# Matmul order and group flags of the wide channel-major projection, and its use for the layer-B queries

A Trainium2 kernel in Tile, reviewed for correctness before it was run.

## The reference

~~~python
import jax, jax.numpy as jnp
from jax import lax
import numpy as np
D_MODEL = 2048
BATCH = 1
SEQ = 256
DEPTH = 2
N_A_LAYERS = DEPTH // 2
N_B_LAYERS = DEPTH - N_A_LAYERS
SSD_EXPAND = 2
SSD_D_INNER = SSD_EXPAND * D_MODEL
SSD_HEAD_DIM = 64
SSD_N_HEADS = SSD_D_INNER // SSD_HEAD_DIM
SSD_N_GROUPS = 8
SSD_HEADS_PER_GROUP = SSD_N_HEADS // SSD_N_GROUPS
SSD_D_STATE = 128
SSD_CONV_W = 4
SSD_CHUNK = 256
SSD_BC_DIM = SSD_N_GROUPS * SSD_D_STATE
SSD_CONV_DIM = SSD_D_INNER + 2 * SSD_BC_DIM
SSD_IN_DIM = SSD_D_INNER + SSD_CONV_DIM + SSD_N_HEADS
DIL_PATTERNS = ((128, 1), (512, 4), (2048, 16))
DIL_N_GROUPS = len(DIL_PATTERNS)
DIL_HEADS = 8
DIL_HEAD_DIM = 128
DIL_Q_WIDTH = DIL_N_GROUPS * DIL_HEADS * DIL_HEAD_DIM
DIL_OUT_WIDTH = DIL_HEADS * DIL_HEAD_DIM
DIL_IN_DIM = DIL_Q_WIDTH + DIL_OUT_WIDTH
DIL_KV_DIM = 2 * DIL_Q_WIDTH
DIL_BLOCK = 128
DEEPNORM_ALPHA = (2 * DEPTH) ** 0.25
DEEPNORM_BETA = (8 * DEPTH) ** -0.25
LN_EPS = 1e-5
RMS_EPS = 1e-5
kernel_name = "hybrid_yoco_ssd_dilated_alibi_deepnorm"
def _layer_norm(x, g, b):
    xf = x.astype(jnp.float32)
    mu = jnp.mean(xf, -1, keepdims=True)
    var = jnp.mean(jnp.square(xf - mu), -1, keepdims=True)
    return ((xf - mu) * lax.rsqrt(var + LN_EPS)).astype(x.dtype) * g + b
def _adaln(c, w, b):
    mod = jax.nn.silu(c) @ w + b
    shift, scale, gate = jnp.split(mod, 3, axis=-1)
    return shift[:, None, :], scale[:, None, :], gate[:, None, :]
def _causal_depthwise_conv(x, w, b):
    y = lax.conv_general_dilated(
        x, w[:, None, :], window_strides=(1,), padding=[(SSD_CONV_W - 1, 0)],
        dimension_numbers=("NWC", "WIO", "NWC"), feature_group_count=x.shape[-1])
    return y + b
def _ssd_chunked(xdt, dtA, Bm, Cm):
    f32 = jnp.float32
    bsz, L = xdt.shape[:2]
    G, K, P, N = SSD_N_GROUPS, SSD_HEADS_PER_GROUP, SSD_HEAD_DIM, SSD_D_STATE
    Lp = -(-L // SSD_CHUNK) * SSD_CHUNK
    nc = Lp // SSD_CHUNK
    def chunks(a):
        a = jnp.pad(a, [(0, 0), (0, Lp - L)] + [(0, 0)] * (a.ndim - 2))
        a = a.reshape((bsz, nc, SSD_CHUNK) + a.shape[2:])
        return jnp.moveaxis(a, 1, 0)
    xs = chunks(xdt.reshape(bsz, L, G, K, P).astype(f32))
    As = chunks(dtA.reshape(bsz, L, G, K).astype(f32))
    Bs = chunks(Bm.astype(f32))
    Cs = chunks(Cm.astype(f32))
    causal = jnp.tril(jnp.ones((SSD_CHUNK, SSD_CHUNK), bool))[None, :, :, None, None]
    def step(state, inp):
        xc, ac, bc, cc = inp
        acum = jnp.cumsum(ac, axis=1)
        seg = acum[:, :, None] - acum[:, None, :]
        decay = jnp.exp(jnp.where(causal, seg, -jnp.inf))
        cb = jnp.einsum("blgn,bsgn->blsg", cc, bc)
        y_diag = jnp.einsum("blsgk,bsgkp->blgkp", cb[..., None] * decay, xc)
        y_off = jnp.einsum("blgn,bgkpn->blgkp", cc, state) * jnp.exp(acum)[..., None]
        tail = jnp.exp(acum[:, -1:] - acum)
        new_state = (state * jnp.exp(acum[:, -1])[..., None, None]
                     + jnp.einsum("bsgn,bsgkp->bgkpn", bc, xc * tail[..., None]))
        return new_state, y_diag + y_off
    state0 = jnp.zeros((bsz, G, K, P, N), f32)
    _, ys = lax.scan(step, state0, (xs, As, Bs, Cs))
    ys = jnp.moveaxis(ys, 0, 1).reshape(bsz, Lp, SSD_N_HEADS * P)
    return ys[:, :L]
def _ssd_mixer(h, in_w, conv_w, conv_b, dt_bias, A_log, D_skip, norm_g, out_w):
    bsz, L, _ = h.shape
    proj = h @ in_w
    z, xBC, dt = jnp.split(proj, [SSD_D_INNER, SSD_D_INNER + SSD_CONV_DIM], axis=-1)
    xBC = jax.nn.silu(_causal_depthwise_conv(xBC, conv_w, conv_b))
    xs, Bm, Cm = jnp.split(xBC, [SSD_D_INNER, SSD_D_INNER + SSD_BC_DIM], axis=-1)
    xs = xs.reshape(bsz, L, SSD_N_HEADS, SSD_HEAD_DIM)
    Bm = Bm.reshape(bsz, L, SSD_N_GROUPS, SSD_D_STATE)
    Cm = Cm.reshape(bsz, L, SSD_N_GROUPS, SSD_D_STATE)
    dt = jax.nn.softplus((dt + dt_bias).astype(jnp.float32))
    A = -jnp.exp(A_log.astype(jnp.float32))
    y = _ssd_chunked(xs * dt[..., None], dt * A, Bm, Cm)
    y = y + (xs * D_skip[:, None]).reshape(bsz, L, SSD_D_INNER)
    y = y * jax.nn.silu(z.astype(jnp.float32))
    yg = y.reshape(bsz, L, SSD_N_GROUPS, -1)
    yg = yg * lax.rsqrt(jnp.mean(jnp.square(yg), -1, keepdims=True) + RMS_EPS)
    y = yg.reshape(bsz, L, SSD_D_INNER).astype(h.dtype) * norm_g
    return y @ out_w
def _alibi_slopes():
    n = DIL_N_GROUPS * DIL_HEADS
    s = 2.0 ** (-8.0 * np.arange(1, n + 1) / n)
    return jnp.asarray(s.reshape(DIL_N_GROUPS, DIL_HEADS), dtype=jnp.float32)
def _dilated_window_attention(q, k, v, window, dilation, slopes):
    f32 = jnp.float32
    bsz, L, H, E = q.shape
    span = window // dilation
    M = -(-L // (dilation * DIL_BLOCK)) * DIL_BLOCK
    nb = M // DIL_BLOCK
    pad = M * dilation - L
    def to_blocks(a):
        a = jnp.pad(a, [(0, 0), (0, pad), (0, 0), (0, 0)])
        a = a.reshape(bsz, M, dilation, H, E).transpose(0, 2, 1, 3, 4)
        return a.reshape(bsz, dilation, nb, DIL_BLOCK, H, E)
    def with_prev(a):
        prev = jnp.pad(a[:, :, :-1], [(0, 0), (0, 0), (1, 0), (0, 0), (0, 0), (0, 0)])
        return jnp.concatenate([prev, a], axis=3)
    qb = to_blocks(q)
    kb = with_prev(to_blocks(k))
    vb = with_prev(to_blocks(v))
    s = jnp.einsum("brnqhe,brnkhe->brnhqk", qb, kb,
                   preferred_element_type=f32) * (E ** -0.5)
    qi = jnp.arange(DIL_BLOCK)[:, None]
    kj = jnp.arange(2 * DIL_BLOCK)[None, :]
    delta = qi + DIL_BLOCK - kj
    valid = (delta >= 0) & (delta <= span)
    first = (jnp.arange(nb) == 0)[:, None, None]
    valid = valid[None] & ~(first & (kj < DIL_BLOCK)[None])
    alibi = -slopes[:, None, None] * (delta * dilation).astype(f32)[None]
    s = jnp.where(valid[None, None, :, None], s + alibi[None, None, None], -jnp.inf)
    m = jnp.max(s, -1, keepdims=True)
    p = jnp.exp(s - m)
    den = jnp.sum(p, -1)
    o = jnp.einsum("brnhqk,brnkhe->brnqhe", p, vb.astype(f32))
    o = o / jnp.moveaxis(den, 3, 4)[..., None]
    lse = jnp.moveaxis(m[..., 0] + jnp.log(den), 3, 4)
    def from_blocks(a):
        a = a.reshape((bsz, dilation, M) + a.shape[4:])
        a = jnp.moveaxis(a, 1, 2).reshape((bsz, M * dilation) + a.shape[3:])
        return a[:, :L]
    return from_blocks(o), from_blocks(lse)
def _shared_kv(x, kv_w):
    bsz, L, _ = x.shape
    k, v = jnp.split(x @ kv_w, 2, axis=-1)
    shp = (bsz, L, DIL_N_GROUPS, DIL_HEADS, DIL_HEAD_DIM)
    return k.reshape(shp), v.reshape(shp)
def _dilated_mixer(h, k_sh, v_sh, in_w, out_w):
    bsz, L, _ = h.shape
    q, z = jnp.split(h @ in_w, [DIL_Q_WIDTH], axis=-1)
    q = q.reshape(bsz, L, DIL_N_GROUPS, DIL_HEADS, DIL_HEAD_DIM)
    slopes = _alibi_slopes()
    outs, lses = [], []
    for g, (window, dilation) in enumerate(DIL_PATTERNS):
        o, lse = _dilated_window_attention(q[:, :, g], k_sh[:, :, g], v_sh[:, :, g],
                                           window, dilation, slopes[g])
        outs.append(o)
        lses.append(lse)
    o = jnp.stack(outs, 2)
    wts = jax.nn.softmax(jnp.stack(lses, 2), axis=2)
    o = jnp.einsum("blghe,blgh->blhe", o, wts).reshape(bsz, L, DIL_OUT_WIDTH)
    o = o.astype(h.dtype) * jax.nn.silu(z)
    return o @ out_w
def setup_inputs(seed: int = 0) -> dict:
    key = jax.random.key(seed)
    ks = jax.random.split(key, 20)
    f32 = jnp.float32
    nA, nB, D = N_A_LAYERS, N_B_LAYERS, D_MODEL
    nrm = lambda k, shp, sc: jax.random.normal(k, shp, f32) * sc
    dt0 = jnp.exp(jax.random.uniform(ks[8], (nA, SSD_N_HEADS), f32,
                                     np.log(1e-3), np.log(1e-1)))
    return {
        "x": nrm(ks[0], (BATCH, SEQ, D), 1.0),
        "c": nrm(ks[1], (BATCH, D), 1.0),
        "ada_w": nrm(ks[2], (DEPTH, D, 3 * D), 0.1 * D ** -0.5),
        "ada_b": nrm(ks[3], (DEPTH, 3 * D), 0.01),
        "ln_g": 1.0 + nrm(ks[4], (DEPTH, D), 0.01),
        "ln_b": nrm(ks[5], (DEPTH, D), 0.01),
        "a_in_w": nrm(ks[6], (nA, D, SSD_IN_DIM), D ** -0.5),
        "a_conv_w": nrm(ks[7], (nA, SSD_CONV_W, SSD_CONV_DIM), SSD_CONV_W ** -0.5),
        "a_conv_b": nrm(ks[9], (nA, SSD_CONV_DIM), 0.01),
        "a_dt_bias": dt0 + jnp.log(-jnp.expm1(-dt0)),
        "a_A_log": jnp.log(jax.random.uniform(ks[10], (nA, SSD_N_HEADS), f32, 1.0, 16.0)),
        "a_D": 1.0 + nrm(ks[11], (nA, SSD_N_HEADS), 0.01),
        "a_norm_g": 1.0 + nrm(ks[12], (nA, SSD_D_INNER), 0.01),
        "a_out_w": nrm(ks[13], (nA, SSD_D_INNER, D), DEEPNORM_BETA * SSD_D_INNER ** -0.5),
        "kv_w": nrm(ks[14], (D, DIL_KV_DIM), D ** -0.5),
        "b_in_w": nrm(ks[15], (nB, D, DIL_IN_DIM), D ** -0.5),
        "b_out_w": nrm(ks[16], (nB, DIL_OUT_WIDTH, D), DEEPNORM_BETA * DIL_OUT_WIDTH ** -0.5),
    }
def reference(x, c, ada_w, ada_b, ln_g, ln_b, a_in_w, a_conv_w, a_conv_b, a_dt_bias,
              a_A_log, a_D, a_norm_g, a_out_w, kv_w, b_in_w, b_out_w):
    k_sh, v_sh = None, None
    for layer in range(DEPTH):
        shift, scale, gate = _adaln(c, ada_w[layer], ada_b[layer])
        h = x * (1.0 + scale) + shift
        if layer < N_A_LAYERS:
            i = layer
            y = _ssd_mixer(h, a_in_w[i], a_conv_w[i], a_conv_b[i], a_dt_bias[i],
                           a_A_log[i], a_D[i], a_norm_g[i], a_out_w[i])
        else:
            i = layer - N_A_LAYERS
            y = _dilated_mixer(h, k_sh, v_sh, b_in_w[i], b_out_w[i])
        x = _layer_norm(DEEPNORM_ALPHA * x + (1.0 + gate) * y, ln_g[layer], ln_b[layer])
        if layer == N_A_LAYERS - 1:
            k_sh, v_sh = _shared_kv(x, kv_w)
    return x
_drawn_inputs = setup_inputs
def setup_inputs(seed=0):
    import zlib
    import numpy as np
    out = dict(_drawn_inputs(seed))
    spreads = {}
    factors = {'ada_b': 6.572, 'ln_g': 4.032, 'ln_b': 3.886, 'a_conv_b': 8.0, 'a_D': 8.0, 'a_norm_g': 8.0}
    for name, (base, spread) in spreads.items():
        noise = np.random.default_rng([zlib.crc32(name.encode()), seed]).standard_normal(out[name].shape)
        drawn = base * np.exp(spread * noise) if base else spread * noise
        out[name] = __import__('jax').numpy.asarray(drawn.astype(out[name].dtype))
    for name, factor in factors.items():
        out[name] = (out[name] * factor).astype(out[name].dtype)
    return out
~~~

## The kernel before

This version read memory that it had not written, or went out of bounds:

~~~text
RuntimeError: Attempt to read data for psum tensor acc_9376 (id: 215) accessed memory that's potentially conflicting with
  - acc_8968 (line 171, id: 210)
~~~

Parts that the change does not touch are left out, as marked.

~~~python
from contextlib import ExitStack
import numpy as np
import concourse.bass as bass
import concourse.tile as tile
from concourse import mybir
from concourse._compat import with_exitstack
F32 = mybir.dt.float32
F32R = mybir.dt.float32r
I32 = mybir.dt.int32
AF = mybir.ActivationFunctionType
ALU = mybir.AluOpType
AX = mybir.AxisListType
PSUM = bass.MemoryType.PSUM
DRAM = bass.MemoryType.DRAM
P = 128
L = 256
D = 2048
KT = D // P
DI = 4096
G = 8
HPG = 8
NH = 64
H = 8
NG = 3
ALPHA = 4.0 ** 0.25
EPS = 1e-5
SCALE = 128.0 ** -0.5
NEG = -1.0e30
SLOPES = [2.0 ** (-8.0 * n / 24.0) for n in range(1, 25)]
_SIZES = [("adab", 2 * 3 * 16), ("convw", 48 * 4), ("convb", 48), ("normg", 32),
# ... lines 31 to 35 left out
NPAR = _o
CI, CT, CM, NCONST = 0, 128, 256, 384
CD, CG, NBIAS = 0, 384, 384 + 384 + 256
@with_exitstack
def trunk(ctx, tc, xT, x, c, par, cst, bias, lnrow, ada, wdt, win, wxs, wout, wk, wv, wbin, wbout, out):
    nc = tc.nc
    V, S, T, PO = nc.vector, nc.scalar, nc.tensor, nc.gpsimd
    cons = ctx.enter_context(tc.tile_pool(name="cons", bufs=1))
    wp = ctx.enter_context(tc.tile_pool(name="wp", bufs=3))
    act = ctx.enter_context(tc.tile_pool(name="act", bufs=1))
    sm = ctx.enter_context(tc.tile_pool(name="sm", bufs=2))
    dr = ctx.enter_context(tc.tile_pool(name="dr", bufs=2, space=DRAM))
    mm = ctx.enter_context(tc.tile_pool(name="mm", bufs=4, space=PSUM))
# ... lines 49 to 52 left out
    cb_ = cons.tile([P, D], F32, name="cb_")
    NB = OFF["adab"][1]
    adab_ = cons.tile([P, NB], F32, name="adab")
    prm = cons.tile([P, NPAR - NB], F32, name="prm")
    crow = prm[:48, :P + KT]
    nc.scalar.dma_start(crow, c)
    cc = cons.tile([P, NCONST], F32, name="cc")
# ... lines 60 to 65 left out
    cons.tile([P, 32], F32, name="pad")
    SHORT, LONG = (16, 16), (0, 0)
    PLACES = ((0, 0), (32, 32), (48, 48), (8, 8), (16, 48), (48, 16), (0, 32), (32, 0), (0, 16), (16, 0), (24, 24), (16, 32))
    def rows(t, b):
        return t.rearrange("(j r) n -> r j n", r=2)[b]
    def load_piece(src):
        raw = wp.tile([P, 1024], F32, name="raw", bufs=6)
        nc.sync.dma_start(raw, src)
        return raw
    def halves_at(off):
        return [wp.tile([P, 1088], F32R, name=n, bufs=4)[:, o:o + 1024] for n, o in zip(("whi", "wlo"), off)]
    def split(raw, into=None, after=None, off=(0, 0)):
        hi, lo = into or halves_at(off)
        copied.append(S.activation(hi, raw, AF.Copy))
        with tc.issue_after(after) if after is not None else ExitStack():
            latest.append(V.tensor_tensor(lo, raw, hi.bitcast(F32), op=ALU.subtract))
        return hi.rearrange("p (k n) -> p k n", k=2), lo.rearrange("p (k n) -> p k n", k=2)
    jobs, latest, copied, pin = [], [], [], [None]
    upcoming, ready, owed = [], [], []
    def settle():
        while owed:
            with tc.issue_after(copied[-1].ins), tc.issue_after(latest[-1].ins):
                owed.pop(0)()
    def first_or(src, q, off=(0, 0)):
        return ready.pop() if ready else split(load_piece(src[q]), off=off)
    def begin_next():
        if upcoming:
            src, q, off = upcoming.pop(0)
            ready.append(split(load_piece(src[q]), off=off))
    def behind_next():
        stack = ExitStack()
        if ready:
            stack.enter_context(tc.issue_after(copied[-1].ins))
            stack.enter_context(tc.issue_after(latest[-1].ins))
        return stack
    def background(n, every=1):
        state[0] += n
        while state[0] >= every and jobs:
            state[0] -= every
            jobs.pop(0)()
    state = [0]
    def cm_piece(src, q, ps, ahi, alo, k0=0, k1=KT, w=None, after=None, ks=(0, 1)):
        hi, lo = w or split(load_piece(src[q]), after=after, off=SHORT)
        for k in ks:
            kt = 2 * q + k
            for n in range(4):
                o = ps[n // 2][:, n % 2, :]
                c_ = slice(n * P, n * P + P)
                first = kt == k0 and n % 2 == 0
                T.matmul(o, hi[:, k, c_], ahi[:, kt, :], start=first, stop=False, skip_group_check=True)
                T.matmul(o, hi[:, k, c_], alo[:, kt, :], start=False, stop=False, skip_group_check=True)
                T.matmul(o, lo[:, k, c_], ahi[:, kt, :], start=False, stop=kt == k1 - 1, skip_group_check=True)
    def acc_pair(pool=None):
        return [(pool or mm).tile([P, 2, L], F32, name="acc") for _ in range(2)]
    def cm_quad(src, ahi, alo, rate=(0, 1), k0=0, off=SHORT):
        ps = acc_pair()
        for q in range(k0 // 2, KT // 2):
            w = first_or(src, q, off)
            if q == KT // 2 - 1:
                begin_next()
            cm_piece(src, q, ps, ahi, alo, k0=k0, w=w)
            background(*rate)
        return ps
    def cm_wide(src, dst, rate=(0, 1), moving=None, later=False, off=SHORT, turn=(0, 1, 2, 3)):
        both, high = moving or (lambda kt: xp[:, kt], lambda kt: xhi[:, kt, :])
        ps = acc_pair()
        for q in range(KT // 4):
            w = first_or(src, q, off)
            if q == 1:
                settle()
            if q == KT // 4 - 1:
                begin_next()
            hi, lo = (t.rearrange("p k n -> p (k n)").rearrange("p (k n) -> p k n", k=4) for t in w)
            for k in range(4):
                kt = 4 * q + k
                for i in turn:
                    n, half = i % 2, (hi, lo)[i // 2][:, k, i % 2 * P:i % 2 * P + P]
                    T.matmul(ps[n] if i < 2 else ps[n][:, 0, :], half, (both if i < 2 else high)(kt),
                             start=kt == 0 and i < 2, stop=kt == KT - 1 and i > 1, skip_group_check=True)
            background(*rate)
        def put():
            for n in range(2):
                S.activation(dst[:, n, :], ps[n][:, 1, :], AF.Copy)
                V.tensor_tensor(dst[:, n, :], ps[n][:, 0, :], dst[:, n, :], op=ALU.add)
        if later:
            owed.append(put)
        else:
            with behind_next():
                put()
    def tiles(ps):
        return [ps[n // 2][:, n % 2, :] for n in range(4)]
    def tm_piece(src, q, ps, ahi, alo, k0=0, k1=KT, w=None):
        tm_mults(q, w or split(load_piece(src[q])), ps, ahi, alo, k0, k1, range(2))
    def tm_mults(q, w, ps, ahi, alo, k0, k1, blocks, cols=slice(0, 512)):
        hi, lo = (t[:, :, cols] for t in w)
        for k in range(2):
            kt = 2 * q + k
            for b in blocks:
                h_, l_ = ahi(kt)[:, b * P:b * P + P], alo(kt)[:, b * P:b * P + P]
                o, part = ps[b][:, cols], cols != slice(0, 512)
                T.matmul(o, h_, hi[:, k, :], start=kt == k0, stop=False, skip_group_check=part)
                T.matmul(o, h_, lo[:, k, :], start=False, stop=False, skip_group_check=part)
                end = T.matmul(o, l_, hi[:, k, :], start=False, stop=kt == k1 - 1, skip_group_check=part)
        return end
    def tm_pair():
        return [mm.tile([P, 512], F32, name="acc") for _ in range(2)]
    def tm_chunk(src, ahi, alo, nk=KT, rate=(0, 1), k0=0, pre=None, split_end=0):
        ps = tm_pair()
        n = nk // 2 - split_end
        for q in range(k0 // 2, n):
            if pre:
                pre(q)
            w = first_or(src, q)
            if q == 1:
                settle()
            if q == nk // 2 - 1:
                begin_next()
            tm_piece(src, q, ps, ahi, alo, k0, nk, w=w)
            background(*rate)
        held = [(q, split(load_piece(src[q]))) for q in range(n, nk // 2)]
        for b in range(2):
            for q, w in held:
                tm_mults(q, w, ps, ahi, alo, k0, nk, (b,))
        return ps
    def split_act(dst_hi, dst_lo, val, hi_engine=None):
        S.activation(dst_hi, val, AF.Copy)
        return V.tensor_tensor(dst_lo, val, dst_hi.bitcast(F32), op=ALU.subtract)
    magic = cons.tile([P, 2], I32, name="magic")
    V.memset(magic, 0x5F3759DF)
    def rsqrt(v, tag):
        y = sm.tile(list(v.shape), F32, name=tag + "y")
        sh = sm.tile(list(v.shape), I32, name=tag + "s")
        V.tensor_scalar(sh, v.bitcast(I32), 1, None, op0=ALU.logical_shift_right)
        V.tensor_tensor(y.bitcast(I32), magic[:, :v.shape[1]], sh, op=ALU.subtract)
        t = sm.tile(list(v.shape), F32, name=tag + "t")
        for _ in range(3):
            V.tensor_tensor(t, y, y, op=ALU.mult)
            V.scalar_tensor_tensor(t, t, -0.5, v, op0=ALU.mult, op1=ALU.mult)
            V.scalar_tensor_tensor(y, t, 1.5, y, op0=ALU.add, op1=ALU.mult)
        return y
    def rsqrt1(v, tag):
        y = sm.tile([P, 1], F32, name=tag + "y", bufs=1)
        t = sm.tile([P, 1], F32, name=tag + "t", bufs=1)
        V.tensor_scalar(y.bitcast(I32), v.bitcast(I32), -0.5, float(0x5F3759DF - (1 << 22) - (1 << 31)),
                        op0=ALU.mult, op1=ALU.add)
        for _ in range(3):
            V.scalar_tensor_tensor(t, y, v, y, op0=ALU.mult, op1=ALU.mult)
            V.scalar_tensor_tensor(y, t, -1.5, y, op0=ALU.add, op1=ALU.mult)
        return y
    KIND = ("shift", "scale", "gate")
    mod = [cons.tile([P, KT, 3], F32, name=f"mod{i}") for i in range(2)]
    gated = [dr.tile([D], F32, name=f"gated{i}", bufs=1) for i in range(2)]
# ... lines 218 to 222 left out
    def ada_load(pool, layer, kind, ct):
        raw = pool.tile([P, D], F32, name="araw", bufs=2)
# ... lines 225 to 234 left out
    def gate_out(layer):
        ada_bias(layer, slice(0, KT), slice(2, 3))
        pt = aux.tile([P, 512], F32, name="aux")[:KT, :P]
        T.transpose(pt, mod[layer][:, :, 2], ident)
        row = sm.tile([KT, P], F32, name="row", bufs=1)
# ... lines 240 to 252 left out
    hp = act.tile([P, 2, KT, L], F32R, name="actT")
    hhi, hlo = hp[:, 0], hp[:, 1]
    slots = ctx.enter_context(tc.tile_pool(name="slots", bufs=1))
    with ExitStack() as cA:
        pa = cA.enter_context(tc.tile_pool(name="pa", bufs=1))
        pxs = cA.enter_context(tc.tile_pool(name="pxs", bufs=2))
        y = [slots.tile([P, 2, 512], F32, name=f"s{g}") for g in range(G)]
        def as_cm(t):
            return t.rearrange("p b n -> p (b n)").rearrange("p (i l) -> p i l", i=4)
        dtT = pa.tile([P, 2, NH], F32, name="dtT")
        vv = pa.tile([P, 128], F32, name="vv")
        cumT = pa.tile([P, 2, NH], F32, name="cumT")
        dec = pa.tile([P, 2, NH], F32, name="dec")
        cumd = dr.tile([64, L], F32, name="cumd", bufs=1)
        with ExitStack() as cS:
            wp1 = cS.enter_context(tc.tile_pool(name="wp1", bufs=2))
            p0 = cS.enter_context(tc.tile_pool(name="p0", bufs=2))
            szt = [p0.tile([P, 2, 512], F32, name="sz") for _ in range(2)]
# ... lines 271 to 275 left out
            def conv(ps, ct, dst):
                w = pv("convw")[:, 4 * ct:4 * ct + 4]
                acc = p0.tile([P, L], F32, name="cacc", bufs=3)
# ... lines 279 to 284 left out
            def bc_conv(g, t):
                for i in range(2):
                    bc[g + i] = p0.tile([P, 2, L], F32, name="bcm", bufs=3)
                    conv(t[2 * i], 32 + g + i, bc[g + i][:, 0, :])
                    conv(t[2 * i + 1], 40 + g + i, bc[g + i][:, 1, :])
            def xs_conv(g, t):
                xs[g] = pxs.tile([P, 4, L], F32, name="xs")
# ... lines 292 to 297 left out
            def xs_wide(g):
                xs[g] = pxs.tile([P, 4, L], F32, name="xs")
# ... lines 300 to 305 left out
            def product(kind, g, pre=None):
                if kind == "xs" and g > 1:
                    return xs_wide(g)
                src, k0, part = begun.get((kind, g), (None, 0, None))
                if src is None:
                    src = win[{"bc": g // 2, "xs": 4 + g, "z": 6 + g}[kind]]
                if kind == "z":
                    ps = tm_chunk(src, hh_, hl_, rate=R, k0=k0, pre=pre)
                    if g not in sz:
                        sz[g] = p0.tile([P, 2, 512], F32, name="sz")
# ... lines 316 to 333 left out
            with ExitStack() as c0:
                pe = c0.enter_context(tc.tile_pool(name="pe", bufs=2))
                full = pe.tile([P, P], F32, name="ones", bufs=1)
                V.memset(full, 1.0)
                def warm(n, at, after=None):
                    for _ in range(n):
                        with tc.issue_after(after.ins) if after is not None else ExitStack():
                            after = T.matmul(at[:, 0, :P], full, full, start=True, stop=True)
                    return after
                at = mm.tile([P, 2, L], F32, name="acc")
                last = warm(6, at)
                crow2 = pe.tile([48, P + KT], F32R, name="crow", bufs=1)
                V.tensor_copy(crow2, crow)
                V.tensor_tensor(crow2[32:, :P], crow[32:, :P], crow2[32:, :P].bitcast(F32), op=ALU.subtract)
                with tc.tile_pool(name="ec", bufs=4, space=PSUM) as ec:
                    for n in range(4):
                        cps = ec.tile([P, 512], F32, name="cps")
                        for j in range(4):
                            with tc.issue_after(last.ins):
                                last = T.matmul(cps[:, j * P:j * P + P],
                                                crow2[:, P + 4 * n + j:P + 4 * n + j + 1].to_broadcast([48, P]),
                                                crow2[:, :P], start=True, stop=True)
                        S.activation(cb_[:, 512 * n:512 * n + 512], cps, AF.Silu)
                    last = warm(14, at, last)
                ex = c0.enter_context(tc.tile_pool(name="ex", bufs=4, space=PSUM))
# ... lines 359 to 365 left out
                def fetch_x(kt):
                    xts[kt // 2] = pe.tile([P, 2, L], F32, name="xt")
                    (nc.sync if kt else nc.scalar).dma_start(xts[kt // 2], xT[:, kt:kt + 2, :])
                def h_step():
                    _, kind, kt = cols[h_step.i]
                    raw = raws[h_step.i]
                    h_step.i += 1
                    if kind == "scale" and kt % 2 == 0 and 0 < kt < KT - 2:
                        fetch_x(kt + 2)
                    if not kt and kind == "scale":
                        part0 = mod[0][:, 0, 2:3]
                        V.scalar_tensor_tensor(raw[:, :D // 2], raw[:, :D // 2], 1.0, cb_[:, :D // 2], op0=ALU.mult,
# ... lines 378 to 390 left out
                    if kind == "shift":
# ... lines 392 to 395 left out
                        t = pe.tile([P, L], F32, name="htmp")
# ... lines 397 to 426 left out
                def begin_piece(i):
                    pieces.append(wp.tile([P, 1024], F32, name="raw", bufs=6))
# ... lines 429 to 432 left out
                def plain(i, after):
# ... lines 434 to 437 left out
                    for n in range(4):
                        with tc.issue_after(after.ins):
                            after = T.matmul(pss[k][n // 2][:, n % 2, :], pieces[i][:, n * P:n * P + P], plain.t,
                                             start=n % 2 == 0, stop=False, skip_group_check=True)
                    return after
                def high_half(i):
# ... lines 444 to 490 left out
                def dt_piece(q, raw):
                    if q == 0:
                        pss["dt"] = mm.tile([P, 2, L], F32, name="acc")[:, 0, :]
# ... lines 494 to 502 left out
                    row = pe.tile([64, L], F32, name="dtrow", bufs=1)
                    S.activation(row, pd[:64], AF.Identity, bias=pv("dtb")[:64])
                    pt = mm.tile([P, 2, L], F32, name="acc")[:, 0, :128]
# ... lines 506 to 516 left out
                for i, (k, q, ends) in enumerate(order):
# ... lines 518 to 524 left out
                    for j in (i, i + 1):
                        if j < len(order) and j not in halves and order[j][0] != "dt":
                            with tc.issue_after(highs[j // 2 - 1]) if j in (7, 9) else ExitStack():
                                halves[j] = split(pieces[j], after=dots[0] if j == 5 else None,
# ... lines 529 to 534 left out
                    z = str(k)[0] == "z"
                    if k in part and k not in begin:
                        begin[k] = 2 * q
                        pss[k] = tm_pair() if z else acc_pair()
# ... lines 539 to 547 left out
                    while h_step.i < min(len(cols), (4, 4, 5, 6, 6, 7, 8, 8)[i] if i < 8 else 4 + (i + 1) * 4 // 7):
                        h_step()
                    while late and h_step.i % 4 == 0:
                        late.pop()()
                while ended:
# ... lines 553 to 555 left out
            aux = cS.enter_context(tc.tile_pool(name="aux", bufs=2, space=PSUM, reuse_waits="tile"))
            aux2 = cS.enter_context(tc.tile_pool(name="aux2", bufs=2, space=PSUM, reuse_waits="tile"))
            px = pe = cS.enter_context(tc.tile_pool(name="px", bufs=2, reuse_waits="tile"))
            R = (1, 10)
            BC = {2: (32, 32), 4: (48, 48), 6: (32, 48)}
            scratch = wp1.tile([P, D], F32, name="araw")
# ... lines 562 to 577 left out
            pc = aux.tile([P, 512], F32, name="aux")[:, :192].rearrange("p (b h) -> p b h", b=3)
            T.matmul(pc[:, 0:2, :], tri, aT, start=True, stop=True)
            T.matmul(pc[:, 2, :], ones, aT[:, 0, :], start=True, stop=True)
            V.tensor_copy(cumT, pc[:, 0:2, :])
            V.tensor_tensor(dec[:, 0, :], pc[:, 2, :], cumT[:, 0, :], op=ALU.subtract)
# ... lines 583 to 585 left out
            pr = aux.tile([P, 512], F32, name="aux")[:64, :L]
# ... lines 587 to 590 left out
            def stage1(g):
                pcb = aux.tile([P, 512], F32, name="aux")[:, :384].rearrange("p (a n) -> p a n", a=3)
                bm, cm_ = bc[g][:, 0, :], bc[g][:, 1, :]
                T.matmul(pcb[:, 0:3:2, :], bm[:, 0:P], cm_, start=True, stop=True)
                T.matmul(pcb[:, 1, :], bm[:, P:L], cm_[:, P:L], start=True, stop=True)
                cb = px.tile([P, 3, P], F32, name="cb")
                V.tensor_tensor(cb[:, 0:2, :], pcb[:, 0:2, :], tri[:, None, :].to_broadcast([P, 2, P]), op=ALU.mult)
                V.tensor_copy(cb[:, 2, :], pcb[:, 2, :])
                segs = []
                for w in range(2):
                    h0 = g * HPG + 4 * w
                    cbc = px.tile([P, 4, 2, P], F32, name="cbc")
                    nc.sync.dma_start(cbc, bass.AP(tensor=cumd.tensor, offset=cumd.offset + h0 * L,
                                                   ap=[[0, P], [L, 4], [P, 2], [1, P]]))
                    seg = px.tile([P, 4, 2, P], F32, name="seg")
# ... lines 606 to 614 left out
                xd = px.tile([P, 2, 512], F32, name="xd", bufs=1)
                for b in range(2):
                    px_ = aux.tile([P, 512], F32, name="aux")
# ... lines 618 to 626 left out
                    if b == 0:
                        xo = px.tile([P, 512], F32, name="xo", bufs=1)
# ... lines 629 to 633 left out
            def stage2(g, segs, xd, cb, xo):
                ss = sm.tile([P, 2], F32, name="ss")
                po = aux.tile([P, 512], F32, name="aux")
                T.matmul(po, cb[:, 2, :], xo, start=True, stop=True)
                V.tensor_tensor(xo.rearrange("p (h e) -> p h e", h=HPG), po.rearrange("p (h e) -> p h e", h=HPG),
                                dec[:, 1, g * HPG:(g + 1) * HPG, None].to_broadcast([P, HPG, 64]), op=ALU.mult)
                V.tensor_tensor(y[g][:, 1, :], xo, y[g][:, 1, :], op=ALU.add)
                for b in range(2):
                    py = aux2.tile([P, 512], F32, name="py")
                    for hh in range(HPG):
                        e_ = slice(64 * hh, 64 * hh + 64)
                        for t_ in (slice(0, 64), slice(64, 128)):
                            T.matmul(py[t_, e_], segs[hh // 4][:, hh % 4, b, t_], xd[:, b, e_], start=True, stop=True)
                    V.tensor_tensor(y[g][:, b, :], py, y[g][:, b, :], op=ALU.add)
                    V.tensor_tensor(y[g][:, b, :], y[g][:, b, :], sz[g][:, b, :], op=ALU.mult)
                    S.activation(py, y[g][:, b, :], AF.Square, accum_out=ss[:, b:b + 1])
                ms = sm.tile([P, 2], F32, name="ms")
# ... lines 651 to 655 left out
            def firsts(kind, g):
                if kind == "xs" and g > 1:
                    return [(wxs[2 * g - 4 + w], 0, PLACES[2 * g - 4 + w]) for w in range(2)]
                src, k0, _ = begun.get((kind, g), (None, 0, None))
# ... lines 660 to 685 left out
            def y_tiles(g):
                for i in range(4):
                    ct = 4 * g + i
                    if i % 2 == 0:
                        pt = aux.tile([P, 512], F32, name="aux").rearrange("p (i l) -> p i l", i=2)
# ... lines 691 to 702 left out
            def last_product(q):
                last_scores(q)
                if q == 5:
                    y_first.extend(pxs.tile([P, 4, L], F32R, name="xs") for _ in range(2))
# ... lines 707 to 710 left out
        aux = ctx.enter_context(tc.tile_pool(name="auxb", bufs=2, space=PSUM, reuse_waits="tile"))
        pn = cA.enter_context(tc.tile_pool(name="pn", bufs=1, reuse_waits="tile"))
        yp = act.tile([P, 2, KT, L], F32R, name="actT")
        yhi = [yp[:, 0], yp[:, 1]]
        ylo = {g: pn.tile([P, 4, L], F32R, name=f"ylo{g}") for g in (1, 2, 3, 4, 7, 5, 6)}
        def y_ahead(q):
            if q % 2 == 0 and q // 2 + 1 < G:
                y_tiles(q // 2 + 1)
        pu = ctx.enter_context(tc.tile_pool(name="pu", bufs=1, side="right"))
        u = [pu.tile([P, D], F32, name=f"u{b}") for b in range(2)]
        st = [sm.tile([P, 5, 6], F32, name=f"st{b}", bufs=1) for b in range(2)]
# ... lines 722 to 726 left out
        def moments(b, k, diag=None):
            mv = sm.tile([P, 2], F32, name=f"e{b}mv", bufs=1)
# ... lines 729 to 731 left out
            ve = sm.tile([P, 1], F32, name=f"e{b}ve", bufs=1)
            V.tensor_scalar(ve, mv[:, 1:2], EPS, 0.5, op0=ALU.add, op1=ALU.mult)
            r = rsqrt1(ve, f"e{b}")
            nb = sm.tile([P, 1], F32, name=f"e{b}nb", bufs=1)
# ... lines 736 to 740 left out
        def normalise(b, c0_, c1_):
            (r, nb), cs_ = norm[b], slice(c0_, c1_)
            if c1_ <= 256 if b == 0 and c0_ < 512 else b == 0 or c1_ <= 512:
                S.activation(u[b][:, cs_], u[b][:, cs_], AF.Identity, bias=nb, scale=r)
            else:
                V.tensor_scalar(u[b][:, cs_], u[b][:, cs_], r, nb, op0=ALU.mult, op1=ALU.add)
        def first_weights(q):
            if q % 3 == 2 and q < 12:
                i = q // 3
                into = [slots.tile([P, 1024], F32R, name=f"s{2 * i + j}") for j in range(2)]
# ... lines 751 to 754 left out
        for n in range(4):
# ... lines 756 to 765 left out
            if n in (0, 3):
                spare = (slots.tile([P, 1024], F32, name="s0") if n == 0 else
                         pn.tile([P, D], F32, name="araw", bufs=2))
            gt = spare[:, 0:512]
            bcast(gt, gated[0], 512 * n)
            for b in range(2):
                xr = pn.tile([P, 512], F32, name="xr") if b else spare[:, 512:1024]
# ... lines 773 to 778 left out
    xp = act.tile([P, KT, 2, L], F32R, name="actT")
    xhi, xlo = xp[:, :, 0, :], xp[:, :, 1, :]
    pb = ctx.enter_context(tc.tile_pool(name="pb", bufs=1))
    hx, lx = (lambda kt: xhi[:, kt, :]), (lambda kt: xlo[:, kt, :])
    def x_tile(kt, blocks=(0, 1)):
        c_ = slice(P * blocks[0], P * blocks[-1] + P)
        pt = aux.tile([P, 512], F32, name="aux")[:, :L]
        for b in blocks:
            T.transpose(pt[:, b * P:b * P + P], u[b][:, kt * P:kt * P + P], ident)
        t = pl.tile([P, L], F32, name="xtmp")
# ... lines 789 to 792 left out
    def x_quad(b):
        pt = aux.tile([P, 512], F32, name="aux").rearrange("p (k n) -> p k n", k=4)
        t = pl.tile([P, 4, P], F32, name="xq", bufs=1)
# ... lines 796 to 808 left out
    def place(i, shape):
        return slots.tile(shape, F32, name=f"s{i}") if i < 8 else pb.tile(shape, F32, name=f"b{i}")
    def evict_v(hq, g, ps):
        vt[hq, g] = place(3 * hq + g if hq == 0 else 9 + g, [P, 2, 512])
        with behind_next():
            for b in range(2):
                S.activation(vt[hq, g][:, b, :], ps[b], AF.Copy)
    with ExitStack() as cL:
        pl = cL.enter_context(tc.tile_pool(name="pl", bufs=3))
        vps = [tm_pair(), tm_pair()]
        def high(i, b):
            for k in range(2):
                kt = 2 * (i // 2) + k
                for w in first_v[i]:
                    T.matmul(vps[i % 2][b], hx(kt)[:, b * P:b * P + P], w[:, k, :], start=kt == 0 and w is first_v[i][0],
                             stop=False)
        def low(i, b):
# ... lines 826 to 846 left out
            low(i, 1)
        for q in range(2, KT // 2):
            if q < KT // 2 - 1:
                x_tile(2 * q + 2)
                x_tile(2 * q + 3)
            for j in range(2):
                with tc.issue_after(end.ins):
                    w = split(load_piece(wv[2 * j][q]), after=tile4.ins if q == 2 else None)
                tm_mults(q, w, vps[j], hx, lx, 0, KT, range(2))
        for g in range(2):
            evict_v(0, g, vps[g])
        R = (1, 2)
        pin[0] = latest[-1].ins
        with tc.issue_after(tile4.ins):
            state[0] = 0
            queue(pl, cols1[11:])
            jobs.append(lambda: gate_out(1))
            upcoming.extend((wk[2 * (2 * g + hq) + w], 0, PLACES[6 * hq + 2 * g + w])
                            for hq in range(2) for g in range(NG) for w in range(2))
            upcoming.extend((wv[1 + 2 * g], 0, LONG) for g in range(NG))
            evict_v(0, 2, tm_chunk(wv[4], hx, lx, rate=R))
            for hq in range(2):
                for g in range(NG):
                    kv[hq, g] = place(3 + 3 * hq + g, [P, 4, L])
                    for w in range(2):
                        cm_wide(wk[2 * (2 * g + hq) + w], kv[hq, g][:, 2 * w:2 * w + 2, :], rate=R, later=True,
                                off=PLACES[6 * hq + 2 * g + w])
            for g in range(NG):
                evict_v(1, g, tm_chunk(wv[1 + 2 * g], hx, lx, rate=R))
            drain()
            late = latest[-1].ins
        ada_bias(1, slice(0, KT), slice(0, 2))
        for kt in range(KT):
            t = pl.tile([P, L], F32, name="htmp")
            S.activation(t, xhi[:, kt, :].bitcast(F32), AF.Identity, bias=shift(1, kt), scale=scale(1, kt))
            V.scalar_tensor_tensor(t, xlo[:, kt, :].bitcast(F32), scale(1, kt), t, op0=ALU.mult, op1=ALU.add)
            split_act(xhi[:, kt, :], xlo[:, kt, :], t)
    cQ = ctx.enter_context(ExitStack())
    pc2 = cQ.enter_context(tc.tile_pool(name="pc2", bufs=2))
    aux2 = ctx.enter_context(tc.tile_pool(name="aux3", bufs=2, space=PSUM))
    bs = pc2.tile([P, NBIAS], F32, name="bs", bufs=1)
    nc.sync.dma_start(bs, bias)
    dmat = bs[:, CD:CD + 384]
    gmask = bs[:, CG:CG + 640]
    R = (0, 1)
    def fetch(n):
        if n % 2 == 0:
            t = pc2.tile([P, 1024], F32, name="pT", bufs=1)
            lnr[n] = [t[:, 512 * j:512 * j + 512] for j in range(2)]
        else:
            lnr[n] = [pc2.tile([P, 512], F32, name=f"sc{j}", bufs=1) for j in range(2)]
        for j in range(2):
            bcast(lnr[n][j], lnrow, j * D + 512 * n)
    def weigh(n, b, i):
        if b == 1 and i == 0 and n < 3:
            fetch(n + 1)
        cs_ = slice(512 * n, 512 * n + 512)
        with tc.issue_after(late):
            V.tensor_tensor(u[b][:, cs_], u[b][:, cs_], lnr[n][i], op=(ALU.mult, ALU.add)[i])
    lnr = {}
    state[0] = 0
    jobs.append(lambda: fetch(0))
    jobs.extend(lambda n=n, b=b, i=i: weigh(n, b, i) for n in range(4) for i in range(2) for b in range(2))
    def queries(hq):
        qq = [pc2.tile([P, 4, L], F32, name=f"q{g}") for g in range(NG)]
        upcoming.extend([(wbin[2 * (2 * g + hq) + w], 0, SHORT) for g in range(NG) for w in range(2)][1:])
        for g in range(NG):
            for w in range(2):
                cm_wide(wbin[2 * (2 * g + hq) + w], qq[g][:, 2 * w:2 * w + 2, :], rate=(1, 1),
                        later=(g, w) != (NG - 1, 1), turn=(0, 1, 3, 2) if hq else (0, 2, 3, 1))
        return qq
    def attend(hq, qq):
        for i in range(4):
            h = 4 * hq + i
            pT = pc2.tile([P, 4, 2, P], F32, name="pT", bufs=1)
            bi = pc2.tile([P, 640], F32, name="bi", bufs=1)
            for g, c_ in enumerate((slice(0, 384), slice(384, 512), slice(512, 640))):
                V.scalar_tensor_tensor(bi[:, c_], dmat if g == 0 else dmat[:, P:2 * P], SLOPES[g * H + h], gmask[:, c_],
                                       op0=ALU.mult, op1=ALU.add)
            for b in range(2):
                sc = pc2.tile([P, 512], F32, name=f"sc{b}", bufs=1)
                pq = aux.tile([P, 512], F32, name="aux")
                qb = slice(b * P, b * P + P)
                T.matmul(pq[:, 0:L], qq[0][:, i, qb], kv[hq, 0][:, i, :], start=True, stop=True)
                for g in range(1, NG):
                    T.matmul(pq[:, (g + 1) * P:(g + 2) * P], qq[g][:, i, qb], kv[hq, g][:, i, qb], start=True, stop=True)
                two = "p (a n) -> p a n"
                bias_b = (bi[:, P:640].rearrange(two, a=2) if b == 0 else
                          bass.AP(tensor=bi.tensor, offset=bi.offset, ap=[bi.ap[0], [384, 2], [1, 256]]))
                V.scalar_tensor_tensor(sc.rearrange(two, a=2), pq.rearrange(two, a=2), SCALE, bias_b,
                                       op0=ALU.mult, op1=ALU.add)
                nm = sm.tile([P, 1], F32, name="nm")
                V.tensor_reduce(nm, sc, axis=AX.X, op=ALU.max, negate=True)
                den = sm.tile([P, 1], F32, name="den")
                S.activation(sc, sc, AF.Exp, bias=nm, accum_out=den)
                V.reciprocal(den, den)
                V.tensor_scalar(sc, sc, den, None, op0=ALU.mult)
                pp = aux2.tile([P, 512], F32, name="po")
                for k in range(4):
                    T.transpose(pp[:, k * P:k * P + P], sc[:, k * P:k * P + P], ident)
                pp = pp.rearrange("p (k n) -> p k n", k=4)
                S.activation(pT[:, 0:2, b, :], pp[:, 0:2, :], AF.Copy)
                V.tensor_copy(pT[:, 2:4, b, :], pp[:, 2:4, :])
            po = aux2.tile([P, 512], F32, name="po")[:, :L]
            head = slice(i * P, i * P + P)
            for b in range(2):
                T.matmul(po, vt[hq, 0][:, b, head], pT[:, b].rearrange("p b n -> p (b n)"), start=b == 0, stop=False)
            for g in range(1, NG):
                for b in range(2):
                    T.matmul(po[:, b * P:b * P + P], vt[hq, g][:, b, head], pT[:, g + 1, b, :], start=False,
                             stop=g == NG - 1 and b == 1)
            V.tensor_copy(qq[0][:, i, :], po)
    oghi, oglo = ([slots.tile([P, 4, L], F32R, name=f"s{2 * hq + i}") for hq in range(2)] for i in range(2))
    def z_gate(hq, qq):
        for w in range(2):
            c_ = slice(2 * w, 2 * w + 2)
            z = qq[1][:, c_, :]
            cm_wide(wbin[2 * (6 + hq) + w], z, rate=(1, 2))
            S.activation(z, z, AF.Silu)
            V.tensor_tensor(z, qq[0][:, c_, :], z, op=ALU.mult)
            gate_end[:] = [split_act(oghi[hq][:, c_, :], oglo[hq][:, c_, :], z).ins]
    held, gate_end = [], []
    def hold(i, into=None):
        raw = load_piece(wbout[2 + i // 4][i % 4])
        if i >= 4:
            part = raw.rearrange("p (k n) -> p k n", k=2)[:, :, 256:]
            with tc.issue_after(gate_end[0]):
                V.tensor_tensor(part, part, gcol[:, None, :].to_broadcast([P, 2, 256]), op=ALU.mult)
        held.append(split(raw, into=into))
    def hold_in(i, k):
        j = 4 + 2 * i + k
        if j < 12:
            return (slots if j < 8 else pb).tile([P, 1024], F32R, name=("s" if j < 8 else "b") + str(j))
        if i == 5:
            return pc2.tile([P, 1024], F32R, name="q2")
        return pc2.tile([P, 1024], F32R, name=("bs", "pT")[k], bufs=1)
    qs = [queries(0)]
    attend(0, qs[0])
    qs.append(queries(1))
    attend(1, qs[1])
    state[0] = 0
    gcol = pc2.tile([P, 512], F32, name="sc1", bufs=1)[:, :256]
    bcast(gcol, gated[1], D - 256)
    jobs.extend(lambda i=i: hold(i, [hold_in(i, k) for k in range(2)]) for i in range(4))
    for hq in range(2):
        z_gate(hq, qs[hq])
    drain()
    gl = act.tile([P, 2, 2, D], F32, name="actT")
# ... lines 995 to 1024 left out
    diag = pc2.tile([P, 512], F32, name="sc0", bufs=1)[:, :P]
    eps, sd = sm.tile([P, 1], F32, name="nm"), sm.tile([P, 1], F32, name="den")
# ... lines 1027 to 1033 left out
    def root(b, between):
        mv, ve, y, t = (sm.tile([P, n], F32, name=f"e{b}{k}", bufs=1) for n, k in ((2, "mv"), (1, "ve"), (1, "y"), (1, "t")))
# ... lines 1036 to 1049 left out
    nb0 = sm.tile([P, 1], F32, name="e0nb", bufs=1)
# ... lines 1051 to 1056 left out
    halves = [ps[1], [None, aux2.tile([P, 512], F32, name="po")]]
# ... lines 1058 to 1061 left out
    cen = [(aux if n < 2 else aux2).tile([P, 512], F32, name="aux" if n < 2 else "po") for n in range(3)]
    def plus(n, end):
        with tc.issue_after(end.ins):
            return T.matmul(cen[n], ident, u[1][:, chunk[n]], start=True, stop=False, skip_group_check=n == 2)
    def centre(n, cols=slice(0, 512)):
        c = slice(512 * n + cols.start, 512 * n + cols.stop)
        return T.matmul(cen[n][:, cols], diag, lnt[:, 0, c], start=False, stop=True, skip_group_check=n == 2)
    def between(mv):
        V.tensor_scalar(diag, ident, mv[:, 0:1], -1.0, op0=ALU.mult, op1=ALU.mult)
# ... lines 1071 to 1089 left out
def _pieces(w, ncol=512, k=2):
    K_, N_ = w.shape
# ... lines 1092 to 1141 left out
def kernel(**inputs):
# ... lines 1143 to 1149 left out
    for name, a in laid.items():
        a = np.ascontiguousarray(a)
        arrays[f"in_{name}"] = a
        args[name] = nc.dram_tensor(f"in_{name}", a.shape, _mybir.dt.from_np(a.dtype), kind="ExternalInput").ap()
    out = nc.dram_tensor("out", (L, D), _mybir.dt.float32, kind="ExternalOutput").ap()
# ... lines 1155 to 1159 left out
~~~

## The change

`cm_wide` projects 256 output channels from split high and low operands. Each PSUM accumulator takes one 512-column product of the high weights with both activation halves, and one 256-column product of the low weights with the high activations. The `turn` argument chooses the order of these four products for each K tile. The change gives the first query pass an order that opens each accumulator with its full-width product, and derives the closing flag from the chosen order so that it falls on the last product of each accumulator.

~~~diff
--- before.py
+++ after.py
@@ -140,9 +140,10 @@
                 kt = 4 * q + k
                 for i in turn:
                     n, half = i % 2, (hi, lo)[i // 2][:, k, i % 2 * P:i % 2 * P + P]
                     T.matmul(ps[n] if i < 2 else ps[n][:, 0, :], half, (both if i < 2 else high)(kt),
-                             start=kt == 0 and i < 2, stop=kt == KT - 1 and i > 1, skip_group_check=True)
+                             start=kt == 0 and i < 2,
+                             stop=kt == KT - 1 and i == [j for j in turn if j % 2 == n][-1], skip_group_check=True)
             background(*rate)
         def put():
             for n in range(2):
                 S.activation(dst[:, n, :], ps[n][:, 1, :], AF.Copy)
@@ -912,9 +913,9 @@
         upcoming.extend([(wbin[2 * (2 * g + hq) + w], 0, SHORT) for g in range(NG) for w in range(2)][1:])
         for g in range(NG):
             for w in range(2):
                 cm_wide(wbin[2 * (2 * g + hq) + w], qq[g][:, 2 * w:2 * w + 2, :], rate=(1, 1),
-                        later=(g, w) != (NG - 1, 1), turn=(0, 1, 3, 2) if hq else (0, 2, 3, 1))
+                        later=(g, w) != (NG - 1, 1), turn=(0, 1, 3, 2) if hq else (0, 2, 1, 3))
         return qq
     def attend(hq, qq):
         for i in range(4):
             h = 4 * hq + i
~~~

## The check

The check is the build for the chip, then a run in the instruction-level simulator with its race detector on. The run must end, and the outputs must be finite and agree with the reference within bounds. The ways it can end:

A. it passes
B. a data race: two accesses to the same memory (SBUF, PSUM or DRAM) that nothing orders, a PSUM bank conflict among them
C. a semaphore race: a wait that different increments can meet, or an increment or clear that is not ordered with a wait and can change what the wait sees
D. deadlock or hang: instructions wait on each other for ever, whether the build finds the cycle, the simulator stops, or the run times out
E. NaN or inf turns up in an output or on the way
F. wrong values: finite, but they differ from the reference by more than the check allows
G. a read of memory that was never written or still holds another tile's data, or an access out of bounds
H. the build refuses the kernel: no space, an operand or instruction that the hardware rules do not allow, or a check of the builder such as low-precision accumulation
I. the chip stops the program with an error

## The review, before the run

**The earlier error.** `acc_8968` comes from line 171, which is `tm_pair`, so it is an accumulator of the V chunks. The reader was the second accumulator of a `cm_wide` call in `queries(0)`. With `(0, 2, 3, 1)` at `kt == 0`, product 3 goes to `ps[1][:, 0, :]` with `start=False`, before product 1 opens `ps[1]`. The PSUM page of the Trainium skill says that a matmul without the first flag adds wherever the written-bit is set. It would therefore have read the V data, and product 1's start would then have discarded its term.

**Opening of each bank, all orders in use.**
- `(0, 2, 1, 3)`, queries of `hq == 0`: 0 starts `ps[0]`, 2 adds to its first half, 1 starts `ps[1]`, 3 adds to its first half. Safe.
- `(0, 1, 3, 2)`, queries of `hq == 1`: 0 and 1 start both banks before 3 and 2. Safe.

Products 0 and 1 write `ps[n]` as `[P, 2, L]`, which is 512 fp32 and one whole bank. The start therefore covers every column that is later added to or read. The two accumulators are separate tiles in separate banks, so neither start clears the other's bits.

**Closing flag.** `[j for j in turn if j % 2 == n][-1]` gives 2 for `n == 0` and 3 for `n == 1` in all three orders. This equals the old `i > 1` here, so the flags keep their values. The names `turn` and `n` are in scope, and `put` has its own `n`. At `kt == 15` nothing writes a bank after its stop.

**Arithmetic.** Each of the 16 K tiles still contributes hi·xhi and lo·xhi to half 0, and hi·xlo to half 1. `put` adds the halves. `i % 2` picks the column block and `i // 2` picks hi or lo, so reordering changes only rounding order.

**Accumulator slots.** `mm` has four buffers and a call takes two. A delayed `put` is issued by `settle()` at `q == 1` of the next call, before a third pair is requested. The last query call has `later=False`, so `owed` is empty before `attend`. First writes still go `ps[0]` then `ps[1]`, so the slot order is unchanged.

**Weights in flight.** `queries` queues five of its six first pieces. The first call loads its own and the next five consume `ready`. The preceding K/V phase queues 15 pieces and consumes all 15, so no stale piece enters the first query.

**Background jobs.** There are 17 `fetch`/`weigh` jobs and 24 background calls at rate `(1, 1)` in `queries(0)`. They finish before `attend(0)` reuses the `pT` and `sc` tags.

**PSUM budget.** `mm` 4, `aux` 2 and `aux2` 2 make eight banks.

**Ordering between engines.** Both reads in `put` go through tracked tiles, so Tile orders them after the final matmuls and orders slot reuse after the reads. No manual semaphore is involved. The `issue_after` edges of `settle` and `behind_next` point to weight splits already traced, and the change adds none.

**Later code.** In `attend`, `po` is opened over all 256 columns by the `g == 0`, `b == 0` matmul before the others add. `z_gate` overwrites `qq[1]` only after both `attend` calls were traced. The hold tiles with `j < 12` reuse s4 to s7 and b8 to b11, whose K and V readers come earlier in the code.

**Least trusted place.** The earlier run stopped at the first query, so that run gives no evidence for anything after it. The output tail is partly left out of view. The build had already scheduled the whole program in nearly the same order, and no fault shows in the visible part.

Chances: A 0.89, B 0.02, C 0.005, D 0.02, E 0.005, F 0.025, G 0.025, H 0.005, I 0.005.

Forecast: A

## The result

The version passed the check. It also gave the right result on a Trainium2 chip.

## Why

The decisive place is the opening of the second accumulator in `cm_wide`. The start rule is `start=kt == 0 and i < 2`, so only products 0 and 1 open a bank. Products 2 and 3 go to `ps[n][:, 0, :]` without a start.

In the version before, the first query pass used `(0, 2, 3, 1)`. At `kt == 0` product 3 reached `ps[1][:, 0, :]` before product 1 had opened it. An accumulating matmul reads its destination, and the slot still held a tile of an earlier `tm_pair`. The tool text fits this: the reader is an `acc` tensor, and the conflicting tile comes from line 171, which counting from the diff header places at the return of `tm_pair`. Product 1's start would then have replaced the bank, so the low-weight term of K tile 0 would have been lost.

With `(0, 2, 1, 3)` each bank is opened before anything adds to it: product 0 before 2, and product 1 before 3. The other two orders, `(0, 1, 3, 2)` for the second query pass and the default `(0, 1, 2, 3)`, already had this property. The starting products write `[P, 2, L]`, which is 512 fp32 per partition and one whole bank. They therefore cover both halves that `put` reads.

The two accumulators are separate tiles, and PSUM tiles are padded to a bank. Starting one cannot clear the other's written-bits, so interleaving 2 between 0 and 1 is harmless.

The new stop expression selects product 2 for `n == 0` and product 3 for `n == 1` in all three orders now used. The old `i > 1` selects the same two. In this version it therefore changes no flag, and the reordering is what removes the fault. Under the old order `(0, 2, 3, 1)` the two expressions differ: the old rule closed `ps[1]` on product 3 and then let product 1 write it. The new stop expression with the old order was not run. By the code it would still have met the unopened read.

The sums are the intended ones. Each K tile contributes the same four products and `put` adds the two halves. Against the old order, the two additions into `ps[1]` change places, and the term of K tile 0 is no longer replaced.

Slot reuse holds by counts. `mm` has four buffers and a call takes two. A delayed `put` is issued by `settle()` at `q == 1` of the next call, so at most two pairs are live. The last query call has `later=False`, which leaves `owed` empty before `attend` reads `qq`. The 17 background jobs fit in the 24 calls made by `queries(0)` at rate `(1, 1)`, so the `pT` and `sc` tags are free of them before `attend(0)`.

The evidence does not settle everything. The error text does not name the query call. The slots of the first two calls can both have come from V chunks, and code order favours the first. The parts left out are vouched for only by the passing run and the correct chip result.

## On a chip

On a chip the written-bits persist from earlier kernels and an unopened accumulation can give wrong numbers without an error, as the Trainium skill's PSUM page says. The orders now used open every bank before adding to it, so by the code `cm_wide` does not depend on that state. The stated chip result was right, but it does not show every timing.

## The review in hindsight

The review forecast A, and A was the result. The deciding step was the walk through the two query orders: "0 starts `ps[0]`, 2 adds to its first half, 1 starts `ps[1]`, 3 adds to its first half. Safe." It first explained the earlier error by the same rule, then checked that the new order removes it and that `(0, 1, 3, 2)` never had it.

It also saw that the new stop expression changes no flag for the orders in use, which kept the explanation on the reordering. The counts for slots, queued pieces and background jobs closed the usual side effects.

One statement was firmer than its evidence. "The earlier run stopped at the first query" is an inference, since the tool text names tiles and a line but no call. The forecast did not depend on it.

## What to carry to other kernels

When the order of matmuls sharing PSUM accumulators changes, write out the first K step for each accumulator separately. Check that the first product to touch each bank is the one with the start flag. Then do the same at the last step for the stop flag. Repeat this for every order that any caller passes, since flags keyed on the product's index rather than on its position can be right for one order and wrong for another.
